# A change to a kernel

A Trainium2 kernel in raw Bass. Each change is traced through the code before it is run; then its result is given, and at the end why.

## The inputs

From the reference program:

~~~python
D_MODEL = 1024
BATCH = 1
SEQ = 512
DEPTH = 2
CHUNK = 64
EPS = 1e-6
HEAD_DIM = 64
ATTN_WIDTH = D_MODEL // 2
ATTN_HEADS = ATTN_WIDTH // HEAD_DIM
ROPE_DIM = HEAD_DIM // 4
ROPE_THETA = 500000.0
IDX_HEADS = 4
IDX_DIM = 64
IDX_SCALE = (IDX_DIM ** -0.5) * (IDX_HEADS ** -0.5)
TOPK_MAX = 256
QBLOCK = 64
CONV_WIDTH = D_MODEL // 2
CONV_GROUPS = 8
CONV_K = 3
N_BRANCH = 2
MLP_HIDDEN = 4 * D_MODEL
PROJ_SIZES = (ATTN_WIDTH, ATTN_WIDTH, ATTN_WIDTH, IDX_HEADS * IDX_DIM, IDX_DIM, IDX_HEADS,
              CONV_WIDTH, CONV_WIDTH, CONV_WIDTH, N_BRANCH * D_MODEL)
IN_COLS = sum(PROJ_SIZES)
DEPTH_2 = 1
ATTN_WIDTH_2 = D_MODEL // 2
ATTN_HEAD_DIM = 64
N_ATTN_HEADS = ATTN_WIDTH_2 // ATTN_HEAD_DIM
MLSTM_WIDTH = D_MODEL - ATTN_WIDTH_2
N_MLSTM_HEADS = 4
MLSTM_HEAD_DIM = MLSTM_WIDTH // N_MLSTM_HEADS
MLSTM_CHUNK = 64
CONV_WIDTH_2 = 4
DILATED_PATTERNS = ((128, 1), (512, 4), (2048, 16))
ATTN_BLOCK = 128
ATTN_SCALE = ATTN_HEAD_DIM ** -0.5
N_MOD = 6
def setup_inputs(seed=0):
    out = dict(first_inputs(seed))
    for name, value in second_inputs(seed + 1).items():
        if name != "x":
            out[name + "_2"] = value
    return out
def setup_inputs(seed=0):
    import zlib
    import numpy as np
    out = dict(_drawn_inputs(seed))
    spreads = {}
    factors = {'g_mix_2': 5.21,
     'b_conv_2': 64.0,
     'b_igate_2': 64.0,
     'q_norm_g_2': 8.0,
     'k_norm_g_2': 8.0,
     'mlstm_norm_g_2': 22.047,
     'g_ffn_2': 11.193}
    for name, (base, spread) in spreads.items():
        noise = np.random.default_rng([zlib.crc32(name.encode()), seed]).standard_normal(out[name].shape)
        drawn = base * np.exp(spread * noise) if base else spread * noise
        out[name] = __import__('jax').numpy.asarray(drawn.astype(out[name].dtype))
    for name, factor in factors.items():
        out[name] = (out[name] * factor).astype(out[name].dtype)
    return out
~~~

## The kernel

This version passes the check below. Parts that the changes do not touch are left out, as marked.

~~~python
import numpy as np
from contextlib import ExitStack
import concourse.bass as bass
from concourse import mybir
F32 = mybir.dt.float32
F32R = mybir.dt.float32r
ALU = mybir.AluOpType
ACT = mybir.ActivationFunctionType
AX_X = mybir.AxisListType.X
P = 128
S = 512
D = 1024
KT = D // P
LAYERS = 2
HEADS, HD = 8, 64
# ... lines 16 to 23 left out
FF_TILES = [8, 8, 6]
# ... lines 25 to 33 left out
C_QA, C_KA, C_VA, C_IF, C_QM, C_KM, C_VM, C_OG, C_OUT, C_FF = 0, 2, 4, 6, 7, 9, 11, 13, 15, 19
HEAD2_SLOTS = [t for t in range(2 * C_IF, 2 * C_OUT) if t != 2 * C_IF + 1]
F_ROW, LOW_ROW = 32, 64
IF_ROWS = LOW_ROW + F_ROW + MH
# ... lines 38 to 43 left out
def feed_forward():
    plan, j, hid = [], C_FF, 0
    for nt in FF_TILES:
        for b in range(nt + 4):
            kind = "down" if b >= nt else "up" if b % 2 else "gate"
            plan.append((j + b, kind, hid, b, nt))
        j, hid = j + nt + 4, hid + nt
# ... lines 51 to 67 stand in the diff
    for t, b in enumerate(SECOND_BANKS):
        j = C_FF + (t - T_FF) // 2
        if t >= T_FF and j in FAST:
# ... lines 71 to 78 left out
BANK_USES, FAST_USES = bank_uses()
# ... lines 80 to 83 left out
TRI = [0, 128, 384, 768, 1280]
TRT = [0, 512, 896, 1152, 1280]
ROPE_SLOT = [0, 1, 2, 4, 5, 6, 7, 8, 9, 10, 11]
ROPE_GROUPS = ((0, 3), (3, 7), (7, 11))
ROTARY = HD // 4
# ... lines 89 to 112 left out
    before = first_tile(B_MLP) // 4
# ... lines 114 to 117 left out
def two_blocks(nc, weights, ada, c_rows, consts, rope, tri_bias, mult_bias, tri_mask, layer_params, params, x_in, selectors, out):
    with ExitStack() as ctx:
        def sb(name, shape, dt=F32, scope=ctx):
            return scope.enter_context(nc.sbuf_tensor(name, shape, dt))
        sb("front", [P, (ROW - FIRST_FREE % ROW) // 4])
        x = sb("x", [P, KT, S])
        a_hi = sb("a_hi", [P, KT, S], F32R)
        a_lo = sb("a_lo", [P, KT, S], F32R)
# ... lines 126 to 168 left out
        b_hi = sb("b_hi", [P, KT, S], F32R, two)
        b_lo = sb("b_lo", [P, KT, S], F32R, two)
        two.close()
# ... lines 172 to 178 stand in the diff
        yc_all = sb("yc", [P, KT * S + 2 * TT * MH], F32, four)
        four.close()
        five = ExitStack()
        ws = sb("ws", [P, 2, 2, HK * P], F32R, five)
        sums_ff = sb("sums", [P, 7, HS], F32, five)
        p1_ff = sb("p1_copy", [P, HS], F32, five)
# ... lines 185 to 187 left out
        xs2_m = sb("xs2_m", [P, 2, HK, HS], F32R, ten)
        ws1_m = sb("ws1_m", [P, 2, HK * P], F32R, ten)
# ... lines 190 to 211 left out
        def sem(name):
            return ctx.enter_context(nc.semaphore(name))
# ... lines 214 to 222 left out
        w_hi_ready = sem("w_hi_ready")
# ... lines 224 to 270 left out
        h_hi = sem("h_hi")
# ... lines 272 to 336 left out
        t_hi = sem("t_hi")
        t_split = sem("t_split")
        raw_copied = sem("raw_copied")
# ... lines 340 to 345 stand in the diff
        s_split = sem("s_split")
        s1_split = sem("s1_split")
        late_hi = sem("late_hi")
# ... lines 349 to 353 left out
        def wcols(t, slot, deep, kt, c0, n):
            return t[:, slot, :].rearrange("p (k c) -> p k c", k=deep)[:, kt, c0:c0 + n]
# ... lines 356 to 383 left out
        def rotary(r, e):
            group = [r < end for _, end in ROPE_GROUPS].index(True)
            at = ROTARY * (2 * (r - ROPE_GROUPS[group][0]) + e)
# ... lines 387 to 389 left out
        def other_half(r, e, half_):
            group = rope_of(r)
            at = ROTARY * (2 * (r - ROPE_GROUPS[group][0]) + e) + half_ * ROTARY // 2
            of = HD * e + (1 - half_) * ROTARY // 2
            return rope_tiles[r][of:of + ROTARY // 2, :], rope_other[group][at:at + ROTARY // 2, :]
        def quad(w, slot, u, kh):
            return w[:, slot, :].rearrange("p (k c) -> p k c", k=KT)[:, HK * kh:HK * (kh + 1), u * P:(u + 1) * P]
        def in_bank(b):
            return ps[b][:, :].rearrange("p (k c) -> p k c", k=HK)
        def by_depth(t):
            return t.rearrange("p (k c) -> p k c", k=HK)
        MLP, FF = 0, 1
        sum_parts = [[[by_depth(t[:, e, :]) for e in range(2)] for t in place]
                     for place in ((ws1_m, ws2_m, ws4_m), (ws[:, 0, :, :], ws[:, 1, :, :], ws4))]
        x_sums = [[[t[:, e, :, :] for e in range(2)] for t in place] for place in ((xs[1], xs[2], xs2_m), xs[0:3])]
# ... lines 405 to 411 stand in the diff
            [*(xs_raw[:, i, 1, :] for i in range(3)), late_raw[:, :]])]
        s1_raw = [by_depth(bias[:, P:P + HK * P]), by_depth(bias[:, 0:HK * P])]
        g_flat = g[:, 0:4, :].rearrange("p a b -> p (a b)")
        sums = [g_flat[:, 0:7 * HS].rearrange("p (a b) -> p a b", a=7), sums_ff[:, :, :]]
        p1_copy = [g_flat[:, 7 * HS:8 * HS], p1_ff[:, :]]
        result = [[t[:, 2 * u:2 * u + 2, :].rearrange("p a b -> p (a b)") for u in range(2)] for t in sums]
        first_sq = [ps[b][:, :] for b in (3, 4, 5, 7)] * 2
        def f32(ap):
            return ap.bitcast(F32)
        @block.sync
        def _(sync):
# ... lines 423 to 447 left out
            for n in range(2, BLOCKS):
                sync.wait_ge(w_lo_ready, 4 * (n - 1))
                if n - 2 in FAST_BLOCKS:
                    sync.wait_ge(s_sum, 4 * FAST_BLOCKS.index(n - 2) + 8)
# ... lines 452 to 461 left out
        def _(pool):
# ... lines 463 to 470 left out
            def split(n, s):
                pool.wait_ge(w_hi_ready, n - 1)
                for e in range(4):
                    low_piece(s, e)
            def split_gates(n, s):
                pool.wait_ge(w_hi_ready, n - 1)
                raw, hi = (m[:, s, :].rearrange("p (k c) -> p k c", k=KT)[:, :, LOW_ROW:IF_ROWS] for m in (w_raw, w_hi))
                nc.gpsimd.tensor_tensor(hi, raw, f32(hi), ALU.subtract).then_inc(w_lo_ready, 4)
# ... lines 479 to 481 left out
            def split_fast(n, k_):
                s = n % 2
                pool.wait_ge(w_hi_ready, n - 1)
# ... lines 485 to 488 left out
                hi, lo = sum_parts[site][0]
                nc.gpsimd.tensor_tensor(lo, s1_raw[site], f32(hi), ALU.subtract).then_inc(s1_split, 1)
# ... lines 491 to 493 left out
            def x_sum_low(l, i):
                hi, lo = x_sums[MLP][i]
                pool.wait_ge(t_hi, nth(l, 4, T_ORDER.index(i)))
                nc.gpsimd.tensor_tensor(lo, x_sums_f32[MLP][i], f32(hi), ALU.subtract).then_inc(t_split, 1)
# ... lines 498 to 520 left out
        def _(pe):
# ... lines 522 to 529 left out
            def product(o, s, deep, depth, c0, m, hi, lo, low, tiles=1, between=None, at=5, slots=None):
                slots = slots or range(depth)
# ... lines 532 to 544 left out
            def tile_pair(o, s, src, ready, low, depth=KT, deep=None, slots=None):
                slots = slots or range(depth)
# ... lines 547 to 600 left out
            def scores(L, pair, part):
# ... lines 602 to 605 left out
                for i, e in SCORE_ORDER[part]:
                    rows = slice(HD * e, HD * e + HD)
# ... lines 608 to 629 left out
            def beside(L, s):
# ... lines 631 to 637 left out
                if LOGIT_SLOT <= s < LOGIT_SLOT + IDX_HEADS:
# ... lines 639 to 643 left out
                    for i, e in LOGIT_ORDER[part]:
                        rows = slice(HD * e, HD * e + HD)
# ... lines 646 to 662 left out
            def fast_block(L, site, k_, j, uses, src=(a_hi, a_lo), moving=None, depth=HK, moving_ready=None):
                s = j % 2
                b11, b21, b22 = ([m[:, HK * kh:HK * (kh + 1), HS * th:HS * (th + 1)] for m in src]
                                 for kh, th in ((0, 0), (1, 0), (1, 1)))
                def raw(u, kh):
                    return [quad(w, s, u, kh) for w in (w_hi, w_lo)]
                def part(o, form, moving):
                    (fh, fl), (mh, ml) = form, moving
                    for kt in range(depth):
                        nc.tensor.matmul(o, fh[:, kt, :], mh[:, kt, :], start=kt == 0, stop=False)
                        nc.tensor.matmul(o, fh[:, kt, :], ml[:, kt, :], start=False, stop=False)
                        last = nc.tensor.matmul(o, fl[:, kt, :], mh[:, kt, :], start=False, stop=kt == depth - 1)
                    return last
                def low_ready(i):
                    pe.wait_ge(w_lo_ready, nth(L, 4 * LAYER_BLOCKS, 4 * j + i))
                def free(b):
                    pe.wait_ge(bank_free[b], nth(L, LAYER_BANKS, uses[b]))
                def x_sum_ready(i):
                    if k_ == 0:
                        pe.wait_ge(t_split, nth(L, 4, T_ORDER.index(i)))
                left, right = slice(0, HS), slice(HS, S)
                forms, moving, moving_ready = sum_parts[site], moving or x_sums[site], moving_ready or x_sum_ready
                free(0)
                low_ready(0)
                part(ps[0][:, left], raw(0, 0), b11).then_inc(part_done, 1)
                free(1)
                low_ready(1)
                part(ps[1][:, left], raw(0, 1), b21).then_inc(part_done, 1)
                pe.wait_ge(s_split, fast_nth(L, k_, 2, 1))
                moving_ready(1)
                part(ps[1][:, right], forms[1], moving[1]).then_inc(part_done, 1)
                free(2)
                pe.wait_ge(s1_split, fast_nth(L, k_, 1, 2))
                moving_ready(0)
                part(ps[2][:, left], forms[0], moving[0]).then_inc(part_done, 1)
                low_ready(2)
                moving_ready(2)
                part(ps[2][:, right], raw(1, 0), moving[2]).then_inc(part_done, 1)
                free(3)
                pe.wait_ge(s_split, fast_nth(L, k_, 2, 2))
                part(ps[3][:, left], forms[2], b22).then_inc(part_done, 1)
# ... lines 704 to 709 stand in the diff
            with pe.Fori(0, LAYERS) as L:
                for j in range(B_MLP):
                    s, t = j % 2, first_tile(j)
                    low = low_parts(L, 4 * j)
                    if j == B_IK:
                        tile(L, t, s, KT, 0, a_hi, a_lo, low, m=HD + IDX_HEADS, tiles=2,
                             between=lambda: sum_squares(L, 0), at=7)
# ... lines 717 to 998 left out
            tile_pair([ps[n][:, :] for n in range(4)], (C_OUT + 2) % 2, (a_hi, a_lo),
                      lambda kt: pe.wait_ge(m_split, kt + 1), lows[2], depth=AT)
            for n in range(4):
                t = T_OUT + KT + 4 + n
                pe.wait_ge(bank_free[n], nth(L, LAYER_BANKS, BANK_USES[t]))
                product(ps[n][:, :], (C_OUT + 3) % 2, AT, AT, n * P, P, lambda kt: a_hi[:, kt, :], lambda kt: a_lo[:, kt, :],
# ... lines 1005 to 1011 stand in the diff
                    if j in FAST:
                        fast_block(L, FF, FAST.index(j), j, FAST_USES[j])
                        j += 1
# ... lines 1015 to 1019 left out
                    if j == C_FF + 1:
                        for u in range(2):
                            pe.wait_ge(bank_free[2 + u], nth(L, LAYER_BANKS, BANK_USES[t + u]))
                        tile_pair((ps[2][:, :], ps[3][:, :]), j % 2, (a_hi, a_lo), normed_ready(1), low)
                        j += 1
                        continue
                    for u in range(2):
                        tile(L, SECOND_BANKS[t + u], j % 2, KT, u * P, a_hi, a_lo, low, uses=BANK_USES[t + u])
                    j += 1
                for b in range(4):
                    t = T_FF + 2 * (j - C_FF)
                    low = low_parts(L, 4 * j)
                    if b == 0:
                        for u in range(2):
                            pe.wait_ge(bank_free[SECOND_BANKS[t + u]], nth(L, LAYER_BANKS, BANK_USES[t + u]))
                        tile_pair([ps[SECOND_BANKS[t + u]][:, :] for u in range(2)], j % 2, (b_hi, b_lo),
                                  lambda kt: pe.wait_ge(h_split, nth(L, 8 * CHUNKS, hid + kt)), low, depth=nt, deep=KT,
                                  slots=slots)
# ... lines 1038 to 1045 stand in the diff
                        tile(L, SECOND_BANKS[t + u], j % 2, KT, u * P, b_hi, b_lo, low, depth=nt, uses=BANK_USES[t + u],
                             slots=slots)
                    j += 1
                hid += nt
        @block.scalar
        def _(act):
            def w_split(L, n, at=0):
                act.wait_ge(w_loaded[n % 2], nth(L, LAYER_BLOCKS // 2, at * 4 + n // 2, 16))
                nc.scalar.activation(w_hi[:, n % 2, :], w_raw[:, n % 2, :], ACT.Copy).then_inc(w_hi_ready, 1)
            def x_parts(n, gain, square_first=False):
                if square_first:
                    nc.scalar.activation(g[:, n % 2, :], x[:, n, :], ACT.Square).then_inc(x_sq, 1)
                nc.scalar.activation(a_hi[:, n, :], x[:, n, :], ACT.Copy, scale=gain).then_inc(x_hi, 1)
# ... lines 1059 to 1082 left out
            def pair_out(L, pair):
                act.wait_ge(pair_done, nth(L, AT, pair))
                nc.scalar.activation(q[:, pair, :], ps[7][:, :], ACT.Copy).then_inc(pair_copied, 1)
            def y_high(L, i):
                act.wait_ge(pair_copied, nth(L, AT, i))
                nc.scalar.activation(y_hi[:, i, :], q[:, i, :], ACT.Copy).then_inc(y_hi_ready, 1)
            act.dma_start(sp[:, :], params).then_inc(params_loaded, 16)
            def first_piece(s, e):
                piece = slice(e * BLK // 4, (e + 1) * BLK // 4)
                nc.scalar.activation(w_hi[:, s, piece], w_raw[:, s, piece], ACT.Copy).then_inc(first_hi, 1)
# ... lines 1093 to 1115 left out
            def beside(L, s, t):
                b = t % 4
                if s < 2:
                    nc.scalar.activation(iq[:, s, :], ps[b][:, :], ACT.Copy).then_inc(bank_free[b], 1)
# ... lines 1120 to 1131 left out
                if 2 * B_CONV <= s < 2 * B_G1 and (s - 2 * B_CONV) % 6 >= 4:
                    i = 2 * ((s - 2 * B_CONV) // 6) + s % 2
                    act.wait_ge(cy_ready, nth(L, AT, i))
                    nc.scalar.activation(y_hi[:, i, :], g[:, 6 + s % 2, :], ACT.Copy).then_inc(cy_hi, 1)
# ... lines 1136 to 1154 left out
            def raw_copies(L, k_, f):
# ... lines 1156 to 1158 left out
                nc.scalar.activation(in_bank(5), quad(w_raw, f % 2, 0, 0), ACT.Copy).then_inc(raw_copied, 1)
            def column_high(f, u):
                raw, hi = (m[:, f % 2, :].rearrange("p (k c) -> p k c", k=KT)[:, :, u * P:(u + 1) * P] for m in (w_raw, w_hi))
                return nc.scalar.activation(hi, raw, ACT.Copy)
            def p1_copy_out(L, site, k_):
                act.wait_ge(part_done, fast_nth(L, k_, 6, 7))
                act.wait_ge(p1_used, fast_nth(L, k_, 1, 1))
                nc.scalar.activation(p1_copy[site], ps[0][:, 0:HS], ACT.Copy).then_inc(p1_copied, 1)
# ... lines 1167 to 1172 left out
            def late_parts(L, site, k_, f):
                act.wait_ge(s_sum, fast_nth(L, k_, 4, 6))
                column_high(f, 1).then_inc(late_hi, 1)
# ... lines 1176 to 1182 left out
            for L in range(LAYERS):
                for j in range(B_MLP):
                    t0, t1 = first_tile(j), first_tile(j + 1)
# ... lines 1186 to 1199 left out
                    if j == B_V + 1:
# ... lines 1201 to 1203 left out
                        act.wait_ge(tile_done, nth(L, LAYER_TILES, t1 - 1))
# ... lines 1205 to 1209 left out
                    for t in range(t0, t1):
# ... lines 1211 to 1218 left out
                        elif j < B_MIX:
                            n = t - first_tile(B_YATT)
                            act.wait_ge(merged_ready, nth(L, KT, n))
                            nc.scalar.activation(b_hi[:, n, :], g[:, n, :], ACT.Copy, scale=0.5).then_inc(merged_hi, 1)
# ... lines 1223 to 1232 left out
                def h_high(c, m):
                    act.wait_ge(h_ready, nth(L, 8 * CHUNKS, c * 8 + m))
                    nc.scalar.activation(b_hi[:, m, :], g[:, 6 + m % 2, :], ACT.Copy).then_inc(h_hi, 1)
# ... lines 1236 to 1239 left out
                def near_far(n):
                    if n == 0:
                        act.wait_ge(rms_ready, nth(L, 2, 1))
                    if n >= 2:
                        act.wait_ge(t_used, nth(L, HK, n - 2))
                    nc.scalar.activation(g[:, n % 2, :], x[:, n, :], ACT.Copy, scale=lp[:, LP_GMLP + n:LP_GMLP + n + 1])
                    nc.scalar.activation(ps[4 + n % 2][:, :], x[:, HK + n, :], ACT.Copy,
                                         scale=lp[:, LP_GMLP + HK + n:LP_GMLP + HK + n + 1]).then_inc(t_near, 1)
                def fast_ups(c):
                    at = B_MLP + 8 * c
                    for b in range(UP):
                        k_ = UP * (c - 1) + b
                        if b + 1 < UP:
                            column_high(at + b + 1, 0).then_inc(w_hi_ready, 1)
# ... lines 1254 to 1269 left out
                        for u in range(2):
# ... lines 1271 to 1274 left out
                            nc.scalar.activation(b_hi[:, m, :], result[MLP][u], ACT.Square).then_inc(h_hi, 1)
# ... lines 1276 to 1298 left out
                def downs(c):
                    last, then = c == CHUNKS - 1, B_MLP + 8 * c + 8
                    for n in range(8, 16):
# ... lines 1302 to 1307 left out
                        if not last and n == 13:
                            column_high(then, 0).then_inc(w_hi_ready, 1)
# ... lines 1310 to 1330 left out
            nc.scalar.activation(shift_parts[:, :, 0], mod[:, 0:KT], ACT.Copy).then_inc(shift_hi, 1)
            act.wait_ge(ms_ready, nth(L, 1, 0))
            nc.scalar.activation(qcol[:, 1, 0:2 * TT], qcol[:, 0, 0:2 * TT], ACT.Sqrt).then_inc(root_ready, 1)
            def modulated(base, shift):
                for n in range(KT):
                    act.wait_ge(xm_ready, base + n + 1)
                    e = base // KT
                    if n == (5, 3)[e]:
                        act.wait_ge(shift_done, e + 1)
                        nc.scalar.activation(shift_row, ps[7][0:2, 0:2 * P], ACT.Copy).then_inc(shift_copied, 1)
# ... lines 1341 to 1357 left out
            for j in range(C_OUT):
                for u in range(2):
# ... lines 1360 to 1364 left out
                    elif j in (C_VA, C_VM):
                        if u:
                            act.wait_ge(v_halves, nth(L, 1, (C_VA, C_VM).index(j)))
# ... lines 1368 to 1389 left out
                    if j in (C_VA + 1, C_VM + 1):
                        first = C_VA if j < C_IF else C_VM
                        for tt in (2 * u, 2 * u + 1):
# ... lines 1393 to 1398 left out
                            nc.scalar.activation(dst, src, ACT.Copy).then_inc(bank_free[n % 4], 1)
# ... lines 1400 to 1415 left out
                    if t == 2 * C_VM + 5:
                        act.wait_ge(m_rows, 1)
                        nc.scalar.activation(row_parts[0:MH, :], row_g, ACT.Copy).then_inc(row_hi, 1)
# ... lines 1419 to 1437 left out
            def m_high(h):
                act.wait_ge(m_out, h + 1)
                nc.scalar.activation(a_hi[:, h, :], g[:, 4 + h, :], ACT.Copy, scale=mgain[:, h:h + 1]).then_inc(m_hi, 1)
# ... lines 1441 to 1454 left out
            nc.scalar.activation(y_hi[:, AT - 1, :], ps[7][:, :], ACT.Copy).then_inc(y_hi_ready, 1)
# ... lines 1456 to 1473 left out
            nc.scalar.activation(shift_parts[:, :, 0], mod[:, 3 * KT:4 * KT], ACT.Copy).then_inc(shift_hi, 1)
            for n in range(KT):
# ... lines 1476 to 1480 left out
                nc.scalar.activation(b_hi[:, n, :], x[:, n, :], ACT.Copy, scale=gs[:, KT + n:KT + n + 1]).then_inc(gate_hi, 1)
# ... lines 1482 to 1486 left out
            def next_weights(j):
                f = j + 1
                if f not in FAST:
                    w_split(L, f)
# ... lines 1491 to 1500 stand in the diff
                    first_fast(f)
                    return
                late_parts(L, FF, FAST.index(f), f)
            def first_fast(f):
                act.wait_ge(h_ready, nth(L, 8 * CHUNKS, 1))
                x_sum_high(L, FF, 1)
                evict(f - 1, 0)
                x_sum_high(L, FF, 0)
                sum_high(L, FF, 0, 1)
                evict(f - 1, 1)
                sum_high(L, FF, 0, 0)
                act.wait_ge(s_sum, fast_nth(L, 0, 4, 6))
                column_high(f, 1).then_inc(late_hi, 1)
# ... lines 1514 to 1529 stand in the diff
                elif kind == "gate":
                    n = hid + b + u
                    if n >= 2:
                        act.wait_ge(h_ready, nth(L, 8 * CHUNKS, n - 2))
                    if j in FAST:
                        act.wait_ge(results_made, FAST.index(j) + 1)
                        nc.scalar.activation(g[:, 4 + u, :], result[FF][u], ACT.Silu, scale=(1.0, -1.0)[u]).then_inc(silu_done, 1)
                    else:
                        nc.scalar.activation(g[:, 4 + u, :], ps[SECOND_BANKS[t + u]][:, :], ACT.Silu).then_inc(silu_done, 1)
                        act.drain().then_inc(bank_free[SECOND_BANKS[t + u]], 1)
# ... lines 1540 to 1548 stand in the diff
                elif j in FAST:
                    p1_copy_out(L, FF, FAST.index(j))
                if j != FAST[0] - 1:
                    for u in range(2):
                        evict(j, u)
        @block.vector
        def _(dve):
            def tt(out_, a, b_, op):
                return nc.vector.tensor_tensor(out_, a, b_, op)
# ... lines 1558 to 1609 left out
            def low_part(L, n, k_, gain):
                dve.wait_ge(x_hi, nth(L, 2 * KT, k_))
                nc.vector.scalar_tensor_tensor(a_lo[:, n, :], x[:, n, :], gain, f32(a_hi[:, n, :]), ALU.mult,
                                               ALU.subtract).then_inc(x_split, 1)
# ... lines 1614 to 1626 left out
            nc.vector.memset(f32(b_hi[:, 0, 0:2 * P]), 0.0).then_inc(warm_set, 1)
# ... lines 1628 to 1636 left out
            for n in range(KT):
# ... lines 1638 to 1640 left out
                nc.vector.scalar_tensor_tensor(a_lo[:, n, :], x[:, n, :], gain, f32(a_hi[:, n, :]), ALU.mult,
                                               ALU.subtract).then_inc(x_split, 1)
# ... lines 1643 to 1668 left out
            def y_low(L, i):
                dve.wait_ge(y_hi_ready, nth(L, AT, i))
                tt(y_lo[:, i, :], q[:, i, :], f32(y_hi[:, i, :]), ALU.subtract).then_inc(y_split, 1)
# ... lines 1672 to 1677 left out
            def convolve(L, s):
                pair, kind, e = (s - 2 * B_CONV) // 6, (s - 2 * B_CONV) % 6 // 2, s % 2
# ... lines 1680 to 1699 left out
            def beside(L, s, t):
# ... lines 1701 to 1752 left out
                if s in TOPK_SLOT:
                    rows = [bias[:, TRI[i]:TRI[i + 1]] for i in range(1, TT)]
# ... lines 1755 to 1760 left out
                    if s == TOPK_SLOT[-1]:
                        left = bias[:, TRI[1]:]
                        nc.vector.tensor_scalar(left, left, 0.5 * (TAKEN + OUTSIDE), NEG, ALU.is_gt, ALU.mult)
                        dve.drain()
                if 2 * B_CONV <= s < 2 * B_G1 and (s - 2 * B_CONV) % 6 >= 4:
                    i = 2 * ((s - 2 * B_CONV) // 6) + s % 2
                    dve.wait_ge(cy_hi, nth(L, AT, i))
                    tt(y_lo[:, i, :], g[:, 6 + s % 2, :], f32(y_hi[:, i, :]), ALU.subtract).then_inc(cy_split, 1)
# ... lines 1769 to 1795 left out
            def x_sums_low(L, site, *which):
                for i in which:
                    hi, lo = x_sums[site][i]
                    dve.wait_ge(t_hi, nth(L, 4, T_ORDER.index(i)))
                    nc.vector.scalar_tensor_tensor(lo, x_sums_f32[site][i], (1.0, -1.0)[i % 2], f32(hi), ALU.mult, ALU.subtract
                                                   ).then_inc(t_split, 1)
            def weight_sums(L, site, k_, f):
                a11, a12, a21, a22 = (quad(w_raw, f % 2, u, kh) for u in range(2) for kh in range(2))
                dve.wait_ge(raw_copied, fast_nth(L, k_, 1, 1))
                dve.wait_ge(s1_split, fast_nth(L, k_, 1, 1))
                tt(s1_raw[site], in_bank(4), a22, ALU.add).then_inc(s_sum, 1)
                tt(a21, in_bank(4), a11, ALU.add).then_inc(s_sum, 1)
                dve.drain()
                tt(in_bank(6), in_bank(5), s1_raw[site], ALU.add).then_inc(s_sum, 1)
                dve.drain()
                tt(in_bank(7), in_bank(6), a12, ALU.add).then_inc(s_sum, 1)
            def sum_low(L, site, k_, i):
                dve.wait_ge(s_hi, fast_nth(L, k_, 3, (2, 1, 3)[i]))
                hi, lo = sum_parts[site][i]
                tt(lo, in_bank((5, 6, 7)[i]), f32(hi), ALU.subtract).then_inc(s_split, 1)
# ... lines 1816 to 1823 left out
            def middle_sums(L, site, k_):
# ... lines 1825 to 1828 left out
                tt(to[:, 3, :], ps[2][:, 0:HS], to[:, 6, :], ALU.add).then_inc(bank_free[2], 1)
# ... lines 1830 to 1832 left out
            with dve.Fori(0, LAYERS) as L:
                for j in range(B_YATT):
                    t0, t1 = first_tile(j), first_tile(j + 1)
                    for u in range(2):
                        beside(L, 2 * j + u, t0 + u if t1 - t0 == 2 else t0 + 2 * u + 1)
                def merged_low(n):
                    dve.wait_ge(merged_hi, nth(L, KT, n))
                    nc.vector.scalar_tensor_tensor(b_lo[:, n, :], g[:, n, :], 0.5, f32(b_hi[:, n, :]), ALU.mult,
                                                   ALU.subtract).then_inc(merged_split, 1)
# ... lines 1842 to 1867 left out
                def chunk(c):
                    last_chunk = c == CHUNKS - 1
                    first, at = first_tile(B_MLP) + c * 16, B_MLP + 8 * c
# ... lines 1871 to 1891 left out
                    def h_low(n):
                        dve.wait_ge(h_ready, nth(L, 8 * CHUNKS, c * 8 + n))
                        dve.wait_ge(h_hi, nth(L, 8 * CHUNKS, c * 8 + n))
                        tt(b_lo[:, n, :], g[:, 6 + n % 2, :], f32(b_hi[:, n, :]), ALU.subtract).then_inc(h_split, 1)
                        dve.drain()
                    def t_forms(n):
                        t1, t2, t3, t4 = (m[:, n, :] for m in x_sums_f32[MLP])
                        near, far = g[:, n % 2, :], ps[4 + n % 2]
                        dve.wait_ge(t_near, nth(L, HK, n))
# ... lines 1901 to 1997 left out
            def modulated(base, e, shift):
                def xm_low(n):
                    dve.wait_ge(xm_hi, base + n + 1)
                    nc.vector.scalar_tensor_tensor(a_lo[:, n, :], g[:, 4 + n % 2, :], mod[:, shift + n:shift + n + 1],
                                                   f32(a_hi[:, n, :]), ALU.add, ALU.subtract).then_inc(xm_split, 1)
# ... lines 2003 to 2041 left out
            for j in range(C_OUT):
                for u in range(2):
# ... lines 2044 to 2052 left out
                    if j == C_IF:
                        dve.wait_ge(tile_done, nth(L, LAYER_TILES, t))
                        row, col, at = (row_b, SP_BF, F_ROW) if u else (row_a, SP_BI, 0)
# ... lines 2056 to 2112 left out
            tt(y_lo[:, AT - 1, :], ps[7][:, :], f32(y_hi[:, AT - 1, :]), ALU.subtract).then_inc(y_split, 1)
# ... lines 2114 to 2143 left out
            def m_low(h):
                dve.wait_ge(m_hi, h + 1)
                nc.vector.scalar_tensor_tensor(a_lo[:, h, :], g[:, 4 + h, :], mgain[:, h:h + 1], f32(a_hi[:, h, :]),
                                               ALU.mult, ALU.subtract).then_inc(m_split, 1)
# ... lines 2148 to 2191 left out
            def gate_low(n):
                dve.wait_ge(gate_hi, n + 1)
                nc.vector.scalar_tensor_tensor(b_lo[:, n, :], x[:, n, :], gs[:, KT + n:KT + n + 1], f32(b_hi[:, n, :]),
                                               ALU.mult, ALU.subtract).then_inc(gate_split, 1)
# ... lines 2196 to 2216 left out
            def x_sums_raw():
# ... lines 2218 to 2220 left out
                for n in range(HK):
                    t1, t2, t3, t4 = (m[:, n, :] for m in x_sums_f32[FF])
                    near, far = cs_rope[:, 0, :], cs_rope[:, 1, :]
# ... lines 2224 to 2227 left out
                    last = [tt(t1, near[:, 0:HS], near[:, HS:S], ALU.subtract)]
                    dve.drain()
                    last.append(nc.vector.scalar_tensor_tensor(t2, far[:, HS:S], far_shift, t1, ALU.add, ALU.add))
                    last.append(nc.vector.scalar_tensor_tensor(t3, far[:, HS:S], apart[:, n:n + 1], near[:, HS:S],
                                                               ALU.add, ALU.subtract))
                    dve.drain()
                    last.append(nc.vector.scalar_tensor_tensor(t4, far[:, 0:HS], far_shift, t2, ALU.add, ALU.subtract))
                    if n == HK - 1:
                        for done in last:
                            done.then_inc(t_raw, 1)
                    dve.drain()
# ... lines 2239 to 2267 stand in the diff
                if j in FAST:
                    if kind == "up":
                        dve.wait_ge(silu_done, hid + b + 1)
# ... lines 2271 to 2292 stand in the diff
                        dve.wait_ge(silu_done, n + 1)
                        silu = g[:, u if n < 2 else 4 + u, :]
                        if j in FAST:
                            nc.vector.scalar_tensor_tensor(g[:, 6 + u, :], result[FF][u], (1.0, -1.0)[u], silu, ALU.mult, ALU.mult)
                        else:
                            dve.wait_ge(tile_done, nth(L, LAYER_TILES, t + u))
                            b_ = SECOND_BANKS[t + u]
                            tt(g[:, 6 + u, :], ps[b_][:, :], silu, ALU.mult).then_inc(bank_free[b_], 1)
# ... lines 2301 to 2312 stand in the diff
                        gate = mod[:, 5 * KT + n:5 * KT + n + 1]
                        if j in FAST:
                            nc.vector.scalar_tensor_tensor(x[:, n, :], result[FF][u], (gate, minus_gate[:, n:n + 1])[u],
                                                           x[:, n, :], ALU.mult, ALU.add)
                        else:
                            dve.wait_ge(tile_done, nth(L, LAYER_TILES, t + u))
                            nc.vector.scalar_tensor_tensor(x[:, n, :], ps[SECOND_BANKS[t + u]][:, :], gate, x[:, n, :],
                                                           ALU.mult, ALU.add).then_inc(bank_free[SECOND_BANKS[t + u]], 1)
# ... lines 2321 to 2327 stand in the diff
    ang = np.arange(S, dtype=np.float32)[:, None] * inv[None, :]
    c = np.zeros((P, 2, S), np.float32)
    for f in range(P):
# ... lines 2331 to 2349 left out
def kernel(**inputs):
# ... lines 2351 to 2376 left out
    for at in (0, LOW_ROW):
        wif[:, at:at + MH], wif[:, at + F_ROW:at + F_ROW + MH] = w[:, 3584:3588], w[:, 3588:3592]
# ... lines 2379 to 2382 left out
    at = 0
    for nt in FF_TILES:
        for i in range(0, nt, 2):
# ... lines 2386 to 2392 stand in the diff
    assert weights.shape[0] == BLOCKS
    def cols(vec):
        return vec.reshape(-1, P).T
# ... lines 2396 to 2400 left out
    def rows4(vec, at=0):
        full = np.zeros((P, 1), vec.dtype)
        full[at:at + MH, 0] = vec
# ... lines 2404 to 2436 left out
~~~

## The check

Each version is built for the chip and then run in the instruction-level simulator with its race detector on. The run must end, and the outputs must be finite and agree with the reference within bounds. A version can fail by a data race, a semaphore race, a deadlock, NaN or inf, wrong values, a read of memory that it has not written, or a refusal by the build. The simulator fills memory that was never written with NaN and refuses most reads of bytes that still belong to an earlier tile. The race detector takes semaphore waits and drains, with what follows from them, as order. Queue order serves between TensorE's matmuls and transposes, except in the row-tile case below; on another engine it does not order a compute instruction's write after an earlier compute instruction's read, whatever the distance. It also counts as data races, when nothing orders them, two engines on one PSUM bank and 32-partition quadrant, reads included; two matmuls from different row tiles of one tiling mode into one bank and quadrant; and two Pool instructions in which different Q7 cores both read or both write the same 16 partitions, the cores being counted from each operand's start partition. A wait on an engine's compute instruction covers its earlier compute instructions. Most reads of SBUF or PSUM bytes last written under another tensor's name are refused, padding included.

## Change 1, to the kernel above

~~~diff
--- before.py
+++ after.py
@@ -51,17 +51,18 @@
     return plan
 def fast_kind(j, kind, hid, b, nt):
     if kind == "down":
-        return 0 < b - nt < (3 if nt == FF_TILES[-1] else 4)
+        return hid > 0 and 0 < b - nt < (3 if nt == FF_TILES[-1] else 4)
     return j >= C_FF + 5
-FIRST_DOWNS = [j for j, kind, hid, b, nt in feed_forward() if b == nt]
+FIRST_DOWNS = [j for j, kind, hid, b, nt in feed_forward() if b == nt and hid > 0]
+H_ROWS = [sum(n // 2 for n in FF_TILES[1:1 + e]) for e in range(len(FF_TILES))]
 FAST = [plan[0] for plan in feed_forward() if fast_kind(*plan)]
 UP = 4
 LAYER_FAST = UP * (CHUNKS - 1)
 FAST_BLOCKS = [l * LAYER_BLOCKS + B_MLP + 8 * c + b for l in range(LAYERS) for c in range(1, CHUNKS) for b in range(UP)]
 FAST_BLOCKS += [LAYERS * LAYER_BLOCKS + j for j in FAST]
 HK, HS = KT // 2, S // 2
-def h_slot(n, nt):
-    return n if n < nt // 2 else HK + n - nt // 2
+def h_slot(n):
+    return n // 2 + n % 2 * HK
 T_ORDER = (1, 0, 2, 3)
 def bank_uses():
     count, tiles, fast = [0] * 4, [], {}
@@ -172,7 +173,8 @@
         one.enter_context(nc.sbuf_tensor("region_1", [P, 2 * KT * S], F32))
         ctx.enter_context(one)
         thirteen = ExitStack()
-        hs = [sb(f"hs{i}", [P, 2, HK, HS], F32R, thirteen) for i in range(2)]
+        hs_all = sb("hs", [P, 2, 2, HK, HS], F32R, thirteen)
+        hs = [hs_all[:, i, :, :, :] for i in range(2)]
         thirteen.close()
         hs_raw = sb("hs_raw", [P, 2, 2, HK * HS])
         four = ExitStack()
@@ -340,6 +342,8 @@
         ht_raw = sem("ht_raw")
         ht_hi = sem("ht_hi")
         ht_split = sem("ht_split")
+        ht_last_hi = sem("ht_last_hi")
+        ht_last = sem("ht_last")
         s_sum = sem("s_sum")
         p1_used = sem("p1_used")
         s_hi = sem("s_hi")
@@ -405,7 +409,7 @@
         for place in x_sums:
             place.append([m[:, 0:HK, HS:S] for m in (a_hi, a_lo)])
         h_sums = [[[t[:, e, :, :] for e in range(2)] for t in (xs[3], *hs)] + [[m[:, 0:HK, HS:S] for m in place]]
-                  for place in ((b_hi, b_lo), (b_hi, b_lo), (a_hi, a_lo))]
+                  for place in ((b_hi, b_lo), (a_hi, a_lo))]
         h_sums_f32 = [t.rearrange("p (n t) -> p n t", n=HK) for t in (xs_raw[:, 3, 1, :], hs_raw[:, 0, 1, :], hs_raw[:, 1, 1, :], late_raw[:, :])]
         x_sums_f32 = [[t.rearrange("p (n t) -> p n t", n=HK) for t in place] for place in (
             (xs_raw[:, 1, 1, :], xs_raw[:, 2, 1, :], yc_all[:, 4 * S:6 * S], g[:, 2:4, :].rearrange("p a b -> p (a b)")),
@@ -704,6 +708,11 @@
                 low_ready(3)
                 moving_ready(3)
                 part(ps[3][:, right], raw(1, 1), moving[3]).then_inc(tile_done, 2)
+            def h_sum_ready(part_, i):
+                if i == 3:
+                    pe.wait_ge(ht_last, part_ + 1)
+                else:
+                    pe.wait_ge(ht_split, H_ROWS[part_ + 1])
             pe.wait_ge(warm_set, 1)
             for _ in range(WARM_UP):
                 nc.tensor.matmul(ps[6][:, 0:2 * P], f32(b_hi[:, 0, 0:P]), f32(b_hi[:, 0, 0:2 * P]), start=True, stop=True)
@@ -1005,7 +1014,7 @@
                         lows[3])
             j, hid = C_FF, 0
             for part_, nt in enumerate(FF_TILES):
-                slots = [h_slot(n, nt) for n in range(nt)]
+                slots = [h_slot(n) for n in range(nt)]
                 for b in range(nt):
                     t = T_FF + 2 * (j - C_FF)
                     low = low_parts(L, 4 * j)
@@ -1038,8 +1047,8 @@
                         j += 1
                         continue
                     if j in FAST:
-                        fast_block(L, FF, FAST.index(j), j, FAST_USES[j], (b_hi, b_lo), h_sums[part_], nt // 2,
-                                   lambda i: pe.wait_ge(ht_split, 4 * part_ + T_ORDER.index(i) + 1))
+                        fast_block(L, FF, FAST.index(j), j, FAST_USES[j], (b_hi, b_lo), h_sums[part_ - 1], nt // 2,
+                                   lambda i: h_sum_ready(part_ - 1, i))
                         j += 1
                         continue
                     for u in range(2):
@@ -1491,10 +1500,8 @@
                     if j in FAST:
                         p1_copy_out(L, FF, FAST.index(j))
                     return
-                column_high(f, 0).then_inc(w_hi_ready, 1)
-                if j in FIRST_DOWNS:
-                    for i in T_ORDER[0:3]:
-                        h_sum_high(FIRST_DOWNS.index(j), i)
+                if j not in FIRST_DOWNS:
+                    column_high(f, 0).then_inc(w_hi_ready, 1)
                 if j in FAST:
                     p1_copy_out(L, FF, FAST.index(j))
                 if f == FAST[0]:
@@ -1514,16 +1521,24 @@
                 x_sum_high(L, FF, 2)
                 sum_high(L, FF, 0, 2)
                 x_sum_high(L, FF, 3)
-            def h_sum_high(part_, i):
-                act.wait_ge(ht_raw, 4 * part_ + T_ORDER.index(i) + 1)
-                deep = FF_TILES[part_] // 2
-                nc.scalar.activation(h_sums[part_][i][0][:, 0:deep, :], h_sums_f32[i][:, 0:deep, :], ACT.Copy).then_inc(ht_hi, 1)
+            def h_row_high(n):
+                act.wait_ge(ht_raw, n + 1)
+                i = n if n < H_ROWS[1] else n - H_ROWS[1]
+                nc.scalar.activation(h_sums[0][0][0][:, i, :], h_sums_f32[0][:, i, :], ACT.Copy)
+                nc.scalar.activation(hs_all[:, :, 0, i, :], hs_raw[:, :, 1, i * HS:(i + 1) * HS], ACT.Copy).then_inc(ht_hi, 1)
+            def h_last_high(part_):
+                deep = FF_TILES[1 + part_] // 2
+                act.wait_ge(ht_split, H_ROWS[1 + part_])
+                nc.scalar.activation(h_sums[part_][3][0][:, 0:deep, :], h_sums_f32[3][:, 0:deep, :], ACT.Copy
+                                     ).then_inc(ht_last_hi, 1)
             def evict(j, u):
                 _, kind, hid, b, nt = feed_forward()[j - C_FF]
                 t = T_FF + 2 * (j - C_FF)
                 act.wait_ge(tile_done, nth(L, LAYER_TILES, t + u))
                 if j + 2 in FAST and u == (j not in FAST):
                     raw_copies(L, FAST.index(j + 2), j + 2)
+                    if j + 1 in FIRST_DOWNS:
+                        column_high(j + 2, 0).then_inc(w_hi_ready, 1)
                 if j == C_FF:
                     act.wait_ge(gate_scaled, u + 1)
                     nc.scalar.activation(g[:, u, :], g[:, u, :], ACT.Silu, bias=shift_sum[:, u:u + 1]).then_inc(silu_done, 1)
@@ -1540,9 +1555,11 @@
                 elif kind == "up":
                     n = hid + b - 1 + u
                     act.wait_ge(h_ready, nth(L, 8 * CHUNKS, n))
-                    nc.scalar.activation(b_hi[:, h_slot(n - hid, nt), :], g[:, 6 + u, :], ACT.Copy).then_inc(h_hi, 1)
+                    nc.scalar.activation(b_hi[:, h_slot(n - hid), :], g[:, 6 + u, :], ACT.Copy).then_inc(h_hi, 1)
+                    if hid > 0 and u == 1:
+                        h_row_high(H_ROWS[FF_TILES.index(nt, 1) - 1] + (b - 1) // 2)
                 if j in FIRST_DOWNS and u == 1:
-                    h_sum_high(FIRST_DOWNS.index(j), T_ORDER[3])
+                    h_last_high(FIRST_DOWNS.index(j))
             for j in range(C_FF, SECOND_BLOCKS):
                 if C_FF + 2 <= j < SECOND_BLOCKS - 1:
                     next_weights(j)
@@ -2239,29 +2256,34 @@
             for j, kind, hid, b, nt in feed_forward():
                 t = T_FF + 2 * (j - C_FF)
                 def h_low(n):
-                    at = h_slot(n - hid, nt)
+                    at = h_slot(n - hid)
                     dve.wait_ge(h_hi, nth(L, 8 * CHUNKS, n))
                     tt(b_lo[:, at, :], g[:, 6 + n % 2, :], f32(b_hi[:, at, :]), ALU.subtract).then_inc(h_split, 1)
-                def h_forms(n):
-                    far, i = divmod(n, nt // 2)
+                def h_forms(i):
                     t1, t2, t3, t4 = (m[:, i, :] for m in h_sums_f32)
-                    left, right = g[:, 6 + n % 2, 0:HS], g[:, 6 + n % 2, HS:S]
-                    if far == 0:
-                        tt(t1, left, right, ALU.subtract)
-                        nc.vector.tensor_copy(t3, right)
-                        return
-                    nc.vector.scalar_tensor_tensor(t2, right, -1.0, t1, ALU.mult, ALU.subtract)
-                    tt(t3, right, t3, ALU.subtract)
+                    (near_l, near_r), (far_l, far_r) = ((g[:, 6 + e, 0:HS], g[:, 6 + e, HS:S]) for e in range(2))
+                    tt(t1, near_l, near_r, ALU.subtract)
+                    tt(t3, far_r, near_r, ALU.subtract)
                     dve.drain()
-                    nc.vector.scalar_tensor_tensor(t4, left, -1.0, t2, ALU.mult, ALU.subtract)
-                def h_sum_low(i):
-                    hi, lo = (m[:, 0:nt // 2, :] for m in h_sums[FIRST_DOWNS.index(j)][i])
-                    dve.wait_ge(ht_hi, 4 * FIRST_DOWNS.index(j) + T_ORDER.index(i) + 1)
-                    tt(lo, h_sums_f32[i][:, 0:nt // 2, :], f32(hi), ALU.subtract).then_inc(ht_split, 1)
+                    nc.vector.scalar_tensor_tensor(t2, far_r, -1.0, t1, ALU.mult, ALU.subtract)
+                    dve.drain().then_inc(ht_raw, 1)
+                    nc.vector.scalar_tensor_tensor(t4, far_l, -1.0, t2, ALU.mult, ALU.subtract)
+                def h_row_low(n):
+                    i = n if n < H_ROWS[1] else n - H_ROWS[1]
+                    dve.drain()
+                    dve.wait_ge(ht_hi, n + 1)
+                    hi, lo = (m[:, i, :] for m in h_sums[0][0])
+                    tt(lo, h_sums_f32[0][:, i, :], f32(hi), ALU.subtract)
+                    tt(hs_all[:, :, 1, i, :], hs_raw[:, :, 1, i * HS:(i + 1) * HS], f32(hs_all[:, :, 0, i, :]), ALU.subtract
+                       ).then_inc(ht_split, 1)
+                def h_last_low(part_):
+                    hi, lo = (m[:, 0:nt // 2, :] for m in h_sums[part_][3])
+                    dve.wait_ge(ht_last_hi, part_ + 1)
+                    tt(lo, h_sums_f32[3][:, 0:nt // 2, :], f32(hi), ALU.subtract).then_inc(ht_last, 1)
                 if j == FAST[0] - 3:
                     x_sums_raw()
                 k_ = FAST.index(j) if j in FAST else -1
-                if j + 1 in FAST:
+                if j + 1 in FAST and j not in FIRST_DOWNS:
                     weight_sums(L, FF, FAST.index(j + 1), j + 1)
                 if j == FAST[0] - 1:
                     x_sums_low(L, FF, 1)
@@ -2271,22 +2293,19 @@
                     first_sums(L, FF, k_)
                 if j + 1 in FAST:
                     sum_low(L, FF, FAST.index(j + 1), 1)
-                if j in FIRST_DOWNS:
-                    h_sum_low(1)
-                    h_sum_low(0)
                 if j == FAST[0] - 1:
                     x_sums_low(L, FF, 0, 2)
                 if j in FAST:
                     middle_sums(L, FF, k_)
                 if j + 1 in FAST:
                     sum_low(L, FF, FAST.index(j + 1), 2)
-                if j in FIRST_DOWNS:
-                    h_sum_low(2)
                 if j == FAST[0] - 1:
                     x_sums_low(L, FF, 3)
                 if j in FAST:
                     last_sums(L, FF, t)
                     dve.drain().then_inc(results_made, 1)
+                if j + 1 in FIRST_DOWNS:
+                    weight_sums(L, FF, FAST.index(j + 2), j + 2)
                 if kind == "up":
                     for u in range(2):
                         n = hid + b - 1 + u
@@ -2301,12 +2320,10 @@
                         dve.drain().then_inc(h_ready, 1)
                     for u in range(2):
                         h_low(hid + b - 1 + u)
-                    for u in range(2):
-                        h_forms(b - 1 + u)
-                    if j + 1 in FIRST_DOWNS:
-                        dve.drain().then_inc(ht_raw, 4)
-                    else:
-                        dve.drain()
+                    if hid > 0:
+                        h_forms((b - 1) // 2)
+                        h_row_low(H_ROWS[FF_TILES.index(nt, 1) - 1] + (b - 1) // 2)
+                    dve.drain()
                 if kind == "down":
                     for u in range(2):
                         n = 2 * (b - nt) + u
@@ -2321,7 +2338,7 @@
                         if nt == FF_TILES[-1]:
                             dve.drain().then_inc(x_final, 1)
                 if j in FIRST_DOWNS:
-                    h_sum_low(3)
+                    h_last_low(FIRST_DOWNS.index(j))
 def rope_constants():
     half = HD // 8
     inv = (1.0 / (np.float32(500000.0) ** (np.arange(0, 2 * half, 2, dtype=np.float32) / np.float32(2 * half)))).astype(np.float32)
@@ -2386,7 +2403,7 @@
             parts += [blocks(a[m][0][:, at + P * i:at + P * i + 256]) for m in ("w_gate_2", "w_up_2")]
         rows = np.zeros((D, D), w.dtype)
         for n in range(nt):
-            rows[P * h_slot(n, nt):P * h_slot(n, nt) + P] = a["w_down_2"][0][at + P * n:at + P * n + P]
+            rows[P * h_slot(n):P * h_slot(n) + P] = a["w_down_2"][0][at + P * n:at + P * n + P]
         parts += [blocks(rows)]
         at += P * nt
     weights = np.concatenate(parts)
~~~

### Trace

1. Hunks in order.
- Plan: `fast_kind` makes downs fast only for `hid > 0`. `FIRST_DOWNS` is narrowed, `H_ROWS` is new, and `h_slot` interleaves.
- SBUF: `hs` becomes two views of one `hs_all`.
- Semaphores: `ht_last_hi` and `ht_last` are added.
- `h_sums` loses one entry.
- PE: `h_sum_ready`, the new `slots`, and indices `part_ - 1`.
- ACT: `column_high(f, 0)` for the block after a first down moves into `evict(f-2)`; `h_row_high` and `h_last_high` are new.
- DVE: `h_forms` by pairs, `h_row_low`, `h_last_low`, and `weight_sums` moved one block earlier at first downs.
- Host: row order of `w_down_2`.

2. Plan numbers. Part 0 is blocks 19..30 (downs 27..30), part 1 is 31..42 (downs 39..42), part 2 is 43..52 (downs 49..52). `FAST` = 24..26, 31..38, 40..42, 43..48, 50, 51. `FIRST_DOWNS` = [39, 49]. `H_ROWS` = [0, 4, 7].

3. Slots. `h_slot` gives 0,4,1,5,2,6,3,7. For nt=6 it gives 0,4,1,5,2,6, so rows 0..2 and 4..6 are used. `fast_block` with depth 3 reads `kt` 0..2 of each half, which matches. The host rows, the `b_hi` writes, the `b_lo` writes and the PE's `slots` all use the same function. Near is the even tile and far the odd one, which is `g[:, 6]` and `g[:, 7]` after each up block. The values agree.

4. The algebra of `h_forms`: t1 = nl-nr, t3 = fr-nr, t2 = -fr-t1, t4 = -fl-t2. The removed code formed the same four. t2 reads t1 after a drain, and t4 reads t2 after `dve.drain().then_inc(ht_raw, 1)`. Closed.

5. Does the ACT read finished rows? `h_row_high(n)` waits `ht_raw` >= n+1. That increment sits on the drain behind t1, t3 and t2, and only these are read. For block 32, n=0 and i=0; for block 38, n=3; for block 44, `FF_TILES.index(6, 1) - 1` = 1, so n=4 and i=0; for block 48, n=6 and i=2. The counts are contiguous.

6. Aliasing. `thirteen.close()` precedes `hs_raw`, so `hs_raw[:, e, 1]` shares bytes with the low half `hs_all[:, e, 1]`. Could a low write destroy raw data still needed? `h_row_low` drains, which covers t4's read of t2, and waits `ht_hi` >= n+1, which covers both ACT reads. It then subtracts in place over the same pattern. Each row is read as `hs_raw` while last written as `hs_raw`, and the PE reads it as `hs` after the low write. High rows are written only as `hs`. Shapes: `hs_all[:, :, 0, i, :]` and `hs_raw[:, :, 1, i*HS:(i+1)*HS]` are both [128, 2, 256]. `hs_all` is 4096 fp32 per partition, the two old tensors together, so nothing grows.

7. Reuse in part 2. Raw rows of block 44 overwrite the low halves read by fast downs 40..42. The DVE reaches `h_forms` for block 44 after `last_sums(L, FF, t)`. The lines inside it are left out, but `h_low` also waits `h_hi`, which the ACT posts after `tile_done` for block 44. That places the PE past 42.

8. The fourth form. For part 1 it goes into `b_hi[:, 0:4, HS:S]`, which block 39 still reads as ordinary hidden data. `h_last_high` is called in `evict(39, 1)` after the wait on `tile_done`, so block 39 is finished, and blocks 40..42 do not read that quarter as data (b11, b21, b22 only). For part 2 it goes into `a_hi`, whose last input use is block 48, while the non-fast block 52 still finds `b_hi` whole. Its source `late_raw` includes t4 of the last row; the wait on `ht_split` >= 4 (then 7) covers that, since t4 is issued earlier on the DVE. `h_last_low` waits `ht_last_hi` and posts `ht_last`. The PE waits `ht_last` >= 1, then 2.

9. PE waits for forms 0..2: `ht_split` >= 4 in part 1 and >= 7 in part 2, one increment per row. The increment is on the second `tt`, and the first is earlier on the same engine. `h_sums[part_ - 1]` with `part_` 0 is never evaluated, as no down of part 0 is fast.

10. Moved weight work around 38/39/40. ACT: `next_weights(38)` does `w_split(39)`, then `p1_copy_out`. `evict(38, 0)` has `40 in FAST` and u == 0, so it runs `raw_copies` and `column_high(40, 0)`. `w_hi_ready` therefore counts 39, then 40. `next_weights(39)` skips the column, so it is counted once. Is slot 0 of `w_hi` free? `tile_done` for block 38 was met, so the PE is past it, and Pool's split of 40 follows `w_hi_ready`, so `w_lo` is free too. The DVE's write of a21 is in column half u=1, and `column_high(40, 0)` reads u=0, so these do not meet.

11. Does the earlier `weight_sums` deadlock or collide? At block 38 the DVE has posted `results_made`, then waits `raw_copied`. The ACT posts that before waiting for `h_ready` of 38. The load of 40 needs `w_lo_ready` through 38 and `s_sum` of 38, both earlier. The other waits of `raw_copies` are left out. Banks 6 and 7 held sums of 38, whose ACT reads are covered by `s_hi` waits inside `sum_low` at block 37. The Pool's read of `s1_raw` is covered by `s1_split`. The ACT next reads the banks in `late_parts`, in `next_weights(39)`. Blocks 48/49/50 repeat this: `evict(48, 0)` qualifies.

12. New boundary 30 to 31. `evict(29, 1)` runs `raw_copies` for 31. At 30, `weight_sums` runs because 30 is not in `FIRST_DOWNS`, the ACT does `column_high(31, 0)` and `late_parts`, and the DVE `sum_low` waits `s_hi`. Nothing in these waits for block 30's own evictions. Blocks 28..30 use the ordinary `tile` path, and the bank counts come from `bank_uses`, which tests `j in FAST`; its body is partly left out. The Pool's choice between split forms is also left out.

13. Are b_hi slots rewritten too early? Up block 32 writes `b_hi` after `tile_done` of 32, hence after downs 27..30. `b_lo` follows `h_hi`. The closing `dve.drain()` orders the reads of `g[:, 6 + u]` before its next write.

14. Weighing. No printed line gives a fault. The riskiest new access is the in-place low write over `hs_raw`, closed by `dve.wait_ge(ht_hi, n + 1)` with the drain before it. Next is the advanced `weight_sums`, closed by `raw_copied`, `s1_split` and the earlier `s_hi` waits. What risk is left lies in omitted lines. The forecast is that the version passes.

Verdict before the run: it passes the check (chance of passing: 82 in 100).

### Result

The version passed the check.

## Why change 1 passed

A near version failed with a data race:

~~~text
RaceCondition: Single-core race (core 0)
WRITE(hs) without proper synchronization with prior op READ(hs_raw) which is DVE instruction #1899, but this WRITE is only synchronized with DVE instructions through #1898.
Prior Instruction I-16892 : DVE TensorScalarPtr out=[dt.float32@late_raw_set:[[1024, 128], [1, 256]]] in=[dt.float32@g_set+3584:[[4096, 128], [1, 256]], -1, dt.float32@hs_raw_set+1024:[[4096, 128], [1, 256]]] op0=AluOpType.mult reverse0=False op1=AluOpType.subtract reverse1=False apply_transpose=False is_tensor_scalar_addr=False is_scalar_tensor_tensor=True is_tensor_tensor_scan=False negate_second_output=False 
[cut]
~~~

From that version to this one:

~~~diff
--- before.py
+++ after.py
@@ -1529,4 +1529,5 @@
             def h_last_high(part_):
                 deep = FF_TILES[1 + part_] // 2
+                act.wait_ge(ht_split, H_ROWS[1 + part_])
                 nc.scalar.activation(h_sums[part_][3][0][:, 0:deep, :], h_sums_f32[3][:, 0:deep, :], ACT.Copy
                                      ).then_inc(ht_last_hi, 1)
@@ -2270,4 +2271,5 @@
                 def h_row_low(n):
                     i = n if n < H_ROWS[1] else n - H_ROWS[1]
+                    dve.drain()
                     dve.wait_ge(ht_hi, n + 1)
                     hi, lo = (m[:, i, :] for m in h_sums[0][0])
~~~

The easiest place to break is the in-place low write in `h_row_low`. `hs` and `hs_raw` share bytes. The `tt` into `hs_all[:, :, 1, i, :]` therefore overwrites the raw t2 row, which the t4 operation in `h_forms` reads.

The wait on `ht_hi` does not cover that read. ACT posts `ht_hi` after `ht_raw`, and `ht_raw` is raised by the drain that stands before t4. The chain orders the write only after what precedes t4.

The message says exactly this. The prior read, #1899, takes `g_set+3584` and `hs_raw_set+1024` and writes `late_raw_set`, so it is t4. The write is synchronized only through #1898. The message prints no writer instruction; it is likely the second `tt` of `h_row_low`.

The deciding rule is the stated check: off TensorE, queue order does not order a write after an earlier read, and a drain does. The added `dve.drain()` after t4 closes it.

The other differing line, `act.wait_ge(ht_split, H_ROWS[1 + part_])`, guards another pair. It orders ACT's read of `late_raw` after t4, because `ht_split` is raised behind the new drain. The message does not name that pair; this version without that wait is not run.

On a chip. No chip run of this version is shown, and a pass in the simulator leaves that open.

The trace in hindsight. The forecast was right. Step 6 decided it: it saw that the low write lands on raw bytes still read by t4, and it named both closures, the drain for t4's read and `ht_hi` for ACT's reads. Step 8 closed the `late_raw` read through `ht_split`. Steps 7, 11 and 12 leaned partly on left-out lines: `last_sums`, the other waits of `raw_copies`, `bank_uses` and Pool's choice of split. The pass settles these for the checker only.

To carry over. When a semaphore is raised between the operation that writes a scratch row and a later operation of the same engine that reads it, and a later write reuses that row through an alias, check that the write is ordered after that read as well. A wait that returns through another engine covers only what stood before the increment.
